# A change to a kernel

A Trainium2 kernel in raw Bass. Each change is traced through the code before it is run; then its result is given, and at the end why.

## The inputs

From the reference program:

~~~python
D_MODEL = 1024
BATCH = 1
SEQ = 512
DEPTH = 1
MEM_LEN = 256
EPS = 1e-6
POOL_WINDOWS = (2, 4, 8, 16)
POOL_GROUPS = len(POOL_WINDOWS)
POOL_GROUP_DIM = D_MODEL // 8
POOL_WIDTH = POOL_GROUPS * POOL_GROUP_DIM
MAX_WINDOW = max(POOL_WINDOWS)
SWA_HEAD_DIM = 64
SWA_HEADS = D_MODEL // SWA_HEAD_DIM
SWA_KV_HEADS = 2
SWA_GROUP = SWA_HEADS // SWA_KV_HEADS
SWA_WIDTH = SWA_HEADS * SWA_HEAD_DIM
SWA_KV_WIDTH = SWA_KV_HEADS * SWA_HEAD_DIM
WINDOW = 128
BLOCK = 128
ROPE_THETA = 10000.0
MEM_HEADS = 4
MEM_HEAD_DIM = D_MODEL // 8
MEM_WIDTH = MEM_HEADS * MEM_HEAD_DIM
N_BRANCHES = 3
IN_WIDTH = POOL_WIDTH + SWA_WIDTH + 2 * SWA_KV_WIDTH + MEM_WIDTH + N_BRANCHES * D_MODEL
PEER_HEADS = 8
N_KEYS = 128
N_EXPERTS = N_KEYS * N_KEYS
PEER_KEY_DIM = 256
PEER_HALF = PEER_KEY_DIM // 2
PEER_TOPK = 16
PEER_CHUNK = 128
NEG_INF = -1e30
kernel_name = "hybrid_pool_swa_mem_peer_block"
_drawn_inputs = setup_inputs
def setup_inputs(seed: int = 0) -> dict:
    key = jax.random.key(seed)
    ks = jax.random.split(key, 24)
    L, D = DEPTH, D_MODEL
    nrm = jax.random.normal
    x = nrm(ks[0], (BATCH, SEQ, D), jnp.float32)
    mem = nrm(ks[1], (BATCH, MEM_LEN, D), jnp.float32)
    positions = (jnp.arange(SEQ, dtype=jnp.int32)[None, :]
                 + jax.random.randint(ks[2], (BATCH, 1), 0, 1024, dtype=jnp.int32))
    return {
        "x": x,
        "mem": mem,
        "positions": positions,
        "norm1_g": 1.0 + 0.05 * nrm(ks[3], (L, D), jnp.float32),
        "mem_norm_g": 1.0 + 0.05 * nrm(ks[4], (L, D), jnp.float32),
        "w_in": nrm(ks[5], (L, D, IN_WIDTH), jnp.float32) * D ** -0.5,
        "w_pool": nrm(ks[6], (L, POOL_GROUPS, POOL_GROUP_DIM, POOL_GROUP_DIM), jnp.float32) * POOL_GROUP_DIM ** -0.5,
        "pool_scale": 1.0 + 0.1 * nrm(ks[7], (L, POOL_WIDTH), jnp.float32),
        "attn_sinks": 0.5 * nrm(ks[8], (L, SWA_HEADS), jnp.float32),
        "w_mem_kv": nrm(ks[9], (L, D, 2 * MEM_WIDTH), jnp.float32) * D ** -0.5,
        "w_branch_pool": nrm(ks[10], (L, POOL_WIDTH, D), jnp.float32) * POOL_WIDTH ** -0.5,
        "w_branch_swa": nrm(ks[11], (L, SWA_WIDTH, D), jnp.float32) * SWA_WIDTH ** -0.5,
        "w_branch_mem": nrm(ks[12], (L, MEM_WIDTH, D), jnp.float32) * MEM_WIDTH ** -0.5,
        "w_out": nrm(ks[13], (L, D, D), jnp.float32) * D ** -0.5,
        "norm2_g": 1.0 + 0.05 * nrm(ks[14], (L, D), jnp.float32),
        "peer_w_q": nrm(ks[15], (L, D, PEER_HEADS * PEER_KEY_DIM), jnp.float32) * D ** -0.5,
        "peer_sub_keys": nrm(ks[16], (L, PEER_HEADS, 2, N_KEYS, PEER_HALF), jnp.float32) * PEER_HALF ** -0.5,
        "peer_u": nrm(ks[17], (L, N_EXPERTS, D), jnp.float32) * D ** -0.5,
        "peer_v": nrm(ks[18], (L, N_EXPERTS, D), jnp.float32) * 0.5,
        "final_norm_g": 1.0 + 0.05 * nrm(ks[19], (D,), jnp.float32),
    }
def setup_inputs(seed=0):
    import zlib
    import numpy as np
    out = dict(_drawn_inputs(seed))
    spreads = {}
    factors = {'mem_norm_g': 3.722, 'attn_sinks': 8.0}
    for name, (base, spread) in spreads.items():
        noise = np.random.default_rng([zlib.crc32(name.encode()), seed]).standard_normal(out[name].shape)
        drawn = base * np.exp(spread * noise) if base else spread * noise
        out[name] = __import__('jax').numpy.asarray(drawn.astype(out[name].dtype))
    for name, factor in factors.items():
        out[name] = (out[name] * factor).astype(out[name].dtype)
    return out
~~~

## The kernel

This version passes the check below. Parts that the changes do not touch are left out, as marked.

~~~python
import math
from contextlib import ExitStack
import concourse.bass as bass
import numpy as np
from concourse import mybir
T, D, P = 512, 1024, 128
TT, KC = T // P, D // P
M = 256
MT = M // P
TD = T - P
DENSE = slice(P, T)
HEAD, WINDOW = 64, 128
POOL_WINDOWS = (2, 4, 8, 16)
PAD = max(POOL_WINDOWS)
PEER_H, TOPK, NKEYS = 8, 16, 128
HK = PEER_H * TOPK
NEXP = NKEYS * NKEYS
NI = NEXP // P
NEG = -1e30
BELOW = -3.0e38
EPS = 1e-6
# ... lines 22 to 27 stand in the diff
S_EV = S_U + NI
CHUNKS = S_EV + NI
RAW = 4
Q_ORDER = [q // 2 + 4 * (q % 2) for q in range(8)]
R_KM, R_K, R_V, R_POOL, R_Q, R_QM, R_PQ, R_U = 0, 4, 5, 6, 10, 18, 22, 38
I_PLAIN, I_GATES = 60, 48
I_SPREAD = 2
# ... lines 35 to 65 left out
def build(nc, dram, out):
    f32, f32r, f16, u32, i32 = (mybir.dt.float32, mybir.dt.float32r, mybir.dt.float16,
                                mybir.dt.uint32, mybir.dt.int32)
    ACT, ALU, AX = mybir.ActivationFunctionType, mybir.AluOpType, mybir.AxisListType
    with ExitStack() as ctx:
# ... lines 71 to 94 left out
        ident = keep("ident", [P])
        gains = keep("gains", [3, KC])
        pscale = keep("pscale", [4])
        sinks = keep("sinks", [16])
# ... lines 99 to 105 left out
        mx = keep("mx", [8])
        mcap = keep("mcap", [8])
        negm = keep("negm", [8])
        sdiff = keep("sdiff", [8])
        sexp = keep("sexp", [8])
        rsum = keep("rsum", [8])
        den = keep("den", [8])
        rinv = keep("rinv", [8])
# ... lines 114 to 127 left out
        mask = a("mask", [2, 2 * WINDOW])
        kdup = a("kdup", [2, WINDOW + T])
        v_sb = a("v_sb", [2, TT, HEAD])
# ... lines 131 to 134 left out
        qr = a("qr", [2, T])
# ... lines 136 to 138 left out
        probT = a("probT", [2, T])
        g = Place(y.at)
        mg_hi = g("mg_hi", [KC, T], f32r)
        mg_lo = g("mg_lo", [KC, T], f32r)
        sg = g("sg", [3, T])
        part = g("part", [3, T])
# ... lines 145 to 152 left out
        prob = (prob0, prob1)
# ... lines 154 to 197 left out
        both01 = ctx.enter_context(nc.psum_tensor("both01", [P, 1024], f32))
        bank = [both01[:, 0:512], both01[:, 512:1024]]
# ... lines 200 to 205 left out
        hi_ready, lo_ready, chunk_used = sem("hi_ready"), sem("lo_ready"), sem("chunk_used")
        value_lo_ready = sem("value_lo_ready")
        proj_read = sem("proj_read")
# ... lines 209 to 219 left out
        swapped, rotated = sem("swapped"), sem("rotated")
        k_ready, v_ready, v_turned = sem("k_ready"), sem("v_ready"), sem("v_turned")
        pooled, mixed = sem("pooled"), sem("mixed")
        y_hi, y_lo = sem("y_hi"), sem("y_lo")
        scored, score_read, capped = sem("scored"), sem("score_read"), sem("capped")
        expd, prob_ready = sem("expd"), sem("prob_ready")
        probT_done, probT_read = sem("probT_done"), sem("probT_read")
        attended = sem("attended")
        gated, branch_read = sem("gated"), sem("branch_read")
        merged, merged_hi, merged_lo = sem("merged"), sem("merged_hi"), sem("merged_lo")
# ... lines 230 to 374 left out
        def _(pool):
            step = Steps(pool, pool_step)
            step(pool.memset(ident[:, :], 0.0))
            pool.affine_select(out=ident[:, :], in_=ident[:, :], compare_op=ALU.not_equal, fill=1.0,
                               base=0, pattern=[[-1, P]], channel_multiplier=1).then_inc(consts, 1)
            step(pool.memset(mask[:, :, :], 0.0))
            for f in range(2):
                step(pool.affine_select(out=mask[:, f, :], in_=mask[:, f, :], compare_op=ALU.is_ge, fill=NEG,
                                        base=WINDOW, pattern=[[-1, 2 * WINDOW]], channel_multiplier=1))
                step(pool.affine_select(out=mask[:, f, :], in_=mask[:, f, :], compare_op=ALU.is_ge, fill=NEG,
                                        base=-1, pattern=[[1, 2 * WINDOW]], channel_multiplier=-1))
            step(pool.affine_select(out=mask[:, 0, :], in_=mask[:, 0, :], compare_op=ALU.is_ge, fill=NEG,
                                    base=-WINDOW, pattern=[[1, 2 * WINDOW]], channel_multiplier=0))
# ... lines 388 to 393 left out
            def low(n, k, pieces=1):
                pool.wait_ge(hi_ready, n + 1)
                for at in range(0, D, D // pieces):
                    cols = slice(at, at + D // pieces)
# ... lines 398 to 425 left out
        def _(pe):
            passes = ((w_hi, 0), (w_hi, 1), (w_lo, 0))
            def chunk(n):
                pe.wait_ge(lo_ready, n + 1)
            def product(dst, slot, rhs, k0=0, k1=KC, r0=0, used=True, before=None):
                for k in range(k0, k1):
                    if before is not None:
                        before(k)
                    for wi, (w, low) in enumerate(passes):
                        last = pe.matmul(dst, w[:, slot, k * P:(k + 1) * P], rhs[low][:, r0 + k - k0, :],
                                         start=(k == k0 and wi == 0), stop=(k == k1 - 1 and wi == 2))
                if used:
                    last.then_inc(chunk_used, 1)
                return last
            def dense_product(dst, n, slot):
# ... lines 441 to 449 left out
                last.then_inc(chunk_used, 1)
            hT = (hT_hi, hT_lo)
            memT = (memT_hi, memT_lo)
            yT = (yT_hi, yT_lo)
            def project(n, rn, rhs, cols=T, strict=False, before=None):
                chunk(n)
                if strict:
                    pe.wait_ge(proj_read, rn)
                elif rn >= 2:
                    pe.wait_ge(proj_read, rn - 1)
                product(bank[0 if strict else rn % 2][:, 0:cols], n % 2, rhs, before=before)
            def turn(src, tok_ready, base, k, first=False):
                if k >= 4 or not first:
                    pe.wait_ge(turned_lo, base + max(k - 3, 0))
# ... lines 464 to 469 left out
            def split_ready(base):
                return lambda k: pe.wait_ge(turned_lo, base + k + 1)
# ... lines 472 to 483 left out
            for q in range(4):
# ... lines 485 to 492 left out
                last.then_inc(chunk_used, 1)
# ... lines 494 to 497 left out
            def turn_values():
                pe.wait_ge(proj_read, R_V + 1)
                for t in range(TT):
                    last = pe.transpose(bank[5][:, t * P:(t + 1) * P], vT[:, t * P:(t + 1) * P], ident[:, :])
                last.then_inc(v_turned, 1)
            def mix(gi):
                pe.wait_ge(pooled, gi + 1)
                if gi >= 2:
                    pe.wait_ge(y_lo, gi - 1)
                pe.matmul(bank[6 + gi % 2][:, :], wpool[:, gi, :], ub[:, PAD:], start=True,
                          stop=True).then_inc(mixed, 1)
            for gi in range(4):
                project(S_POOL + gi, R_POOL + gi, hT)
                if gi == 0:
                    turn_values()
                else:
                    mix(gi - 1)
# ... lines 515 to 545 stand in the diff
                    for n in (2 * j, 2 * j + 1):
                        for half in range(2):
# ... lines 548 to 553 stand in the diff
                    for n in (2 * j, 2 * j + 1):
                        for half in range(2):
                            last = pe.matmul(bank[1][:, n * P:(n + 1) * P], vm[:, half, u * P:(u + 1) * P],
                                             probT[:, j, (n % 2 * 2 + half) * P:(n % 2 * 2 + half + 1) * P],
                                             start=(half == 0), stop=(half == 1))
                last.then_inc(attended, 1)
            pe.wait_ge(vm_read, 1)
            pe.wait_ge(v_ready, 1)
            pe.wait_ge(k_ready, 1)
            for u in range(8):
                kv = u % 2
                pe.wait_ge(rotated, 1 + u + 1)
                if u >= 1:
                    pe.wait_ge(score_read, 4 * u)
                for n in range(TT):
                    for h in range(2):
                        last = pe.matmul(bank[2 + 2 * h + n // 2][:, n % 2 * 2 * WINDOW:(n % 2 + 1) * 2 * WINDOW],
                                         qr[h * HEAD:(h + 1) * HEAD, u % 2, n * P:(n + 1) * P],
                                         kdup[h * HEAD:(h + 1) * HEAD, kv, n * P:n * P + 2 * WINDOW],
                                         start=True, stop=True)
                        if n % 2:
                            last.then_inc(scored, 1)
# ... lines 576 to 583 stand in the diff
                for n in range(TT):
                    last = pe.matmul(mem_scores(u, n), qr[:, u % 2, n * P:(n + 1) * P], kmT[:, u, :],
# ... lines 586 to 615 stand in the diff
                        before(t)
                    for w, low_l in ((w_hi, 0), (w_lo, 0), (w_hi, 1)):
                        for half in range(2):
                            last = pe.matmul(bank[2 * t + half][:, :], lhs[low_l][:, t * P:(t + 1) * P],
                                             w[:, slot, half * 512:(half + 1) * 512],
                                             start=first and low_l == 0 and w is w_hi, stop=final and low_l == 1)
                    if final and t < TT - 1:
# ... lines 623 to 637 stand in the diff
            def next_turn(k):
                if k + 4 < KC:
                    turn(x2n, MT + TT + 1, 2 * KC, k + 4)
                pe.wait_ge(turned_lo, 2 * KC + k + 1)
            def queries(c0, dc, before=None):
                rn = R_PQ + dc
                chunk(c0 + (S_PQ + dc))
                pe.wait_ge(proj_read, c0 + (rn - 1))
                product(bank[rn % 2][:, :], (S_PQ + dc) % 2, hT, before=before)
            def sub_scores(c0, dc):
                b = dc % 2
                pe.wait_ge(proj_read, c0 + (R_PQ + dc + 1))
                pe.wait_ge(sub_read, c0 + (dc + 1))
# ... lines 651 to 662 left out
            def experts(i0, di):
                n, rn = S_U + di, R_U + di
                pe.wait_ge(proj_read, rn - 1 + i0)
# ... lines 666 to 695 left out
            def weigh(i0, di, first=False, final=False):
# ... lines 697 to 705 left out
                for t in range(1, TT):
                    if first and t == TT - 1:
                        pe.wait_ge(proj_read, R_U + NI)
# ... lines 709 to 723 left out
                last.then_inc(chunk_used, 1)
# ... lines 725 to 732 left out
        def _(act):
# ... lines 734 to 736 left out
            def split(base, loop=0):
                slot = base % RAW
                act.wait_ge(raw_loaded[slot], loop * (16 // RAW) + (base // RAW + 1) * 16)
                if base >= 2:
                    act.wait_ge(chunk_used, loop + (base - 1))
                act.activation(w_hi[:, base % 2, :], raw[:, slot, :], ACT.Copy).then_inc(hi_ready, 1)
# ... lines 743 to 748 left out
            act.activation(std[:, 0:MT], ssum[:, 0:MT], ACT.Sqrt, scale=1.0 / D,
                           bias=eps[:, :]).then_inc(std_ready, 1)
# ... lines 751 to 753 left out
            for k in range(KC):
                act.wait_ge(turned, k + 1)
                act.activation(memT_hi[:, k, :], bank[k][:, 0:M], ACT.Copy,
                               scale=gains[:, 1, k:k + 1]).then_inc(turned_hi, 1)
            def deviation(dst, src, t, col):
                step(act.activation(dst[:, t, :], src[:, t, :], ACT.Square, accum_out=ssum[:, col:col + 1]))
                act.activation(std[:, col:col + 1], ssum[:, col:col + 1], ACT.Sqrt, scale=1.0 / D,
                               bias=eps[:, :]).then_inc(std_ready, 1)
            def turn_high(gain, base, k):
                act.wait_ge(turned, base + k + 1)
                act.activation(hT_hi[:, k, :], bank[4 + k % 4][:, :], ACT.Copy,
                               scale=gains[:, gain, k:k + 1]).then_inc(turned_hi, 1)
# ... lines 766 to 768 left out
            for h in range(4):
# ... lines 770 to 772 left out
                act.wait_ge(chunk_used, S_KM + h + 1)
                split(S_KM + h + 2)
                act.activation(kmT[:, h, :], bank[(R_KM + h) % 2][:, 0:M], ACT.Copy).then_inc(proj_read, 1)
# ... lines 776 to 786 left out
            act.activation(sinT[:, :], sinT[:, :], ACT.Sin, scale=freq[:, 1:2]).then_inc(sines, 1)
            def swap(j, rn, n):
                act.wait_ge(chunk_used, n + 1)
# ... lines 790 to 795 left out
                last.then_inc(swapped, 1)
# ... lines 797 to 799 left out
            act.wait_ge(chunk_used, S_V + 1)
            act.wait_ge(proj_read, R_K + 1)
            act.activation(vT[:, :], bank[R_V % 2][:, :], ACT.Copy).then_inc(proj_read, 1)
# ... lines 803 to 809 left out
            def place_values():
                act.wait_ge(v_turned, 1)
                vb = bank[5][:, :].rearrange("p (t c) -> p t c", t=TT)
                for kv in range(2):
                    last = act.activation(v_sb[:, kv, :, :], vb[:, :, kv * HEAD:(kv + 1) * HEAD], ACT.Copy)
                last.then_inc(v_ready, 1)
            def mix_high(gi):
                act.wait_ge(mixed, gi + 1)
                act.activation(yT_hi[:, gi, :], bank[6 + gi % 2][:, :], ACT.Copy,
                               scale=pscale[:, gi:gi + 1]).then_inc(y_hi, 1)
            for gi in range(4):
                split(S_POOL + gi + 2)
                if gi == 0:
                    double_keys()
                if gi == 1:
                    place_values()
                if gi >= 1:
                    mix_high(gi - 1)
# ... lines 828 to 845 stand in the diff
                                   ACT.Copy).then_inc(probT_read, 1)
# ... lines 847 to 896 stand in the diff
                act.wait_ge(x2_ready, t + 1)
                deviation(x2n, x_sb, t, t)
            split(S_OUT + KC - 1 + 2)
            for k in range(KC):
                turn_high(2, 2 * KC, k)
            with act.Fori(0, 2 * PEER_H - 4 + 1, 4) as c0:
                for dc in range(4):
                    base = S_PQ + dc
                    act.wait_ge(chunk_used, base + 1 + c0)
                    split(base + 2, loop=c0)
                    act.activation(qs[:, dc % 2, :], bank[(R_PQ + dc) % 2][:, :], ACT.Copy).then_inc(proj_read, 1)
            def gelu(i0, di, j0):
                base = S_U + di
                split(base + 2, loop=i0)
                act.wait_ge(chunk_used, base + 1 + i0)
# ... lines 912 to 914 left out
                act.activation(abuf[:, di % 4, :], bank[6 + (R_U + di) % 2][:, 0:TD],
                               ACT.Gelu_apprx_tanh).then_inc(proj_read, 1)
                if di % 2:
                    at = di % 4 // 2
                    act.wait_ge(proj_read, i0 + (R_U + di + 1))
# ... lines 920 to 928 left out
            act.activation(FV[:, :, :], FV[:, :, :], ACT.Exp).then_inc(exp_final, 1)
# ... lines 930 to 932 left out
            def gates_out(b0, first=False):
                for half in range(2):
                    if not first:
                        act.wait_ge(g_stored[half], b0 * (4 * 16))
                    for k in range(PER):
                        di = half * PER + k
                        gelu(b0 * (2 * PER) + I_PLAIN, di, b0 * PER + I_PLAIN // 2)
                        for b in range(2):
                            act.wait_ge(gate_mm, b0 * (4 * PER) + (2 * di + b + 1))
                            t0 = k * TOK_I + b * TOK_I // 2
                            act.activation(gstage[:, half, :, t0:t0 + TOK_I // 2].rearrange("p i t -> p t i"),
                                           bank[2 + b][:, :].rearrange("p (t i) -> p t i", i=NKEYS),
                                           ACT.Copy, scale=1.0 / GATE_SCALE).then_inc(gate_read, 1)
# ... lines 946 to 948 left out
            def weigh_high(i0, di):
                act.wait_ge(weighted, i0 + (di + 1))
                act.activation(wT_hi[:, di % 2, :], wf[:, di % 2, :], ACT.Copy).then_inc(weighted_hi, 1)
# ... lines 952 to 972 left out
            for t in range(TT):
                act.wait_ge(x3_ready, t + 1)
                step(act.activation(junk[:, :], x_sb[:, t, :], ACT.Square, accum_out=ssum[:, t:t + 1]))
                act.activation(std[:, t:t + 1], ssum[:, t:t + 1], ACT.Sqrt, scale=1.0 / D,
                               bias=eps[:, :]).then_inc(final_std, 1)
        @block.vector
        def _(dve):
# ... lines 980 to 984 left out
            def normalise(dst, src, t, col):
                dve.tensor_scalar(dst[:, t, :], src[:, t, :], rstd[:, col:col + 1], None, ALU.mult).then_inc(normed, 1)
# ... lines 987 to 991 left out
            for k in range(KC):
                dve.wait_ge(turned_hi, k + 1)
                dve.scalar_tensor_tensor(out=memT_lo[:, k, :], in0=bank[k][:, 0:M],
                                         scalar=gains[:, 1, k:k + 1], in1=memT_hi[:, k, :].bitcast(f32),
                                         op0=ALU.mult, op1=ALU.subtract).then_inc(turned_lo, 1)
# ... lines 997 to 1010 left out
            for made, (dst, quarter) in enumerate(((sinT, 0.0), (cosT, 0.25))):
# ... lines 1012 to 1016 left out
                step(dve.scalar_tensor_tensor(out=posf, in0=turns, scalar=-c3, in1=dst[:, :], op0=ALU.mult, op1=ALU.add))
                step(dve.tensor_scalar(turns, posf, quarter * two_pi, limit, ALU.add, ALU.min))
                dve.tensor_scalar(dst[:, :], turns, -limit, None, ALU.max).then_inc(angles, 1)
                dve.wait_ge(angles, made + 1)
            dve.wait_ge(consts, 2)
            for gi, w in enumerate(POOL_WINDOWS):
                last = dve.tensor_scalar(rcnt[:, gi, :], rcnt[:, gi, :], float(w), None, ALU.min)
            step(last)
            step(dve.reciprocal(rcnt[:, :, :], rcnt[:, :, :]))
            def turn_low(gain, base):
                for k in range(KC):
                    dve.wait_ge(turned_hi, base + k + 1)
                    dve.scalar_tensor_tensor(out=hT_lo[:, k, :], in0=bank[4 + k % 4][:, :],
                                             scalar=gains[:, gain, k:k + 1], in1=hT_hi[:, k, :].bitcast(f32),
                                             op0=ALU.mult, op1=ALU.subtract).then_inc(turned_lo, 1)
            turn_low(0, KC)
            dve.wait_ge(sines, 2)
            def rotate_bank(j, rn, dst):
                dve.wait_ge(swapped, j + 1)
                dve.tensor_tensor(dst, bank[rn % 2 if j < 3 else 0][:, :], cosT[:, :], ALU.mult).then_inc(proj_read, 1)
            def rotate(j, rn, dst, bank_done=False):
                if not bank_done:
                    rotate_bank(j, rn, dst)
                step(dve.tensor_tensor(swp[:, :], swp[:, :], sinT[:, :], ALU.mult))
                dve.tensor_tensor(dst, dst, swp[:, :], ALU.add).then_inc(rotated, 1)
            rotate(0, R_K, k_rot[:, :])
            def window(gi):
                dve.wait_ge(chunk_used, S_POOL + gi + 1)
                if gi == 0:
                    dve.wait_ge(proj_read, R_V + 1)
                if gi >= 1:
                    dve.wait_ge(pooled, gi)
                dve.tensor_copy(sA[:, PAD:], bank[(R_POOL + gi) % 2][:, :]).then_inc(proj_read, 1)
                dve.wait_ge(proj_read, R_POOL + gi + 1)
                if gi >= 1:
                    dve.wait_ge(mixed, gi)
                step(dve.tensor_scalar(ub[:, PAD:], sA[:, PAD:], -1.0, None, ALU.mult))
# ... lines 1054 to 1062 left out
                dve.tensor_tensor(ub[:, PAD:2 * PAD], dst[:, PAD:2 * PAD], ub[:, PAD:2 * PAD],
                                  ALU.add).then_inc(pooled, 1)
            def mix_low(gi):
                dve.wait_ge(y_hi, gi + 1)
                dve.scalar_tensor_tensor(out=yT_lo[:, gi, :], in0=bank[6 + gi % 2][:, :],
                                         scalar=pscale[:, gi:gi + 1], in1=yT_hi[:, gi, :].bitcast(f32),
                                         op0=ALU.mult, op1=ALU.subtract).then_inc(y_lo, 1)
            for gi in range(4):
                window(gi)
                if gi >= 1:
                    mix_low(gi - 1)
            rotate(1, R_Q, qr[:, 0, :])
            mix_low(3)
            def outputs_low(row, made):
                dve.wait_ge(y_hi, made)
                dve.tensor_tensor(yT_lo[:, row, :], bank[1][:, :], yT_hi[:, row, :].bitcast(f32),
# ... lines 1079 to 1121 stand in the diff
                    last = dve.reduce_max(mx[:, n:n + 1], mem_scores(u, n), AX.X)
                step(last)
                dve.wait_ge(probT_done, 28 if u == 0 else 32 + 2 * (u - 1))
                dve.tensor_scalar(negm[:, 0:TT], mx[:, 0:TT], -(P ** -0.5), None, ALU.mult).then_inc(capped, 1)
                if u == 0:
                    outputs_low(8 + 7, 12)
                dve.wait_ge(score_read, 32 + 4 * (u + 1))
                dve.wait_ge(prob_ready, 32 + 4 * u)
                step(dve.reciprocal(rinv[:, 0:TT], rsum[:, 0:TT]))
                for n in range(TT):
                    dve.tensor_scalar(prob[u % 2][:, n, 0, :], prob[u % 2][:, n, 0, :], rinv[:, n:n + 1], None,
                                      ALU.mult).then_inc(prob_ready, 1)
                if u >= 1:
                    outputs_low(4 + u - 1, 12 + u)
            outputs_low(4 + 3, 16)
            dve.sem_inc(branch_read, 3)
            first_step, per_turn = step.value, 1
            with dve.Fori(0, KC) as c:
# ... lines 1140 to 1146 stand in the diff
                dve.tensor_tensor(part[:, 0, :], part[:, 0, :], part[:, 1, :], ALU.add).then_inc(merged, 1)
                dve.wait_ge(merged_hi, c + 1)
                dve.tensor_tensor(mg_lo[:, bass.ds(c, 1), :], part[:, 0:1, :],
                                  mg_hi[:, bass.ds(c, 1), :].bitcast(f32), ALU.subtract).then_inc(merged_lo, 1)
                dve.wait_ge(merged_lo, c + 1)
                assert step.made == per_turn
            step.value = first_step + per_turn * KC
            for t in range(TT):
                if t < TT - 1:
                    dve.wait_ge(summed, t + 1)
                else:
                    dve.wait_ge(chunk_used, S_PQ)
                for half in range(2):
                    cols = slice(half * 512, (half + 1) * 512)
                    last = dve.tensor_tensor(x_sb[:, t, cols], x_sb[:, t, cols], bank[2 * t + half][:, :], ALU.add)
# ... lines 1162 to 1189 left out
            dve.wait_ge(proj_read, R_U)
# ... lines 1191 to 1197 left out
            def expert_dot(k0, dk):
                slot = dk % SLOTS
                dve.wait_ge(gathered[slot], k0 * (16 // SLOTS) + (dk // SLOTS + 1) * 16)
# ... lines 1201 to 1339 left out
            def weigh(i0, di, first=False):
# ... lines 1341 to 1344 left out
                if not first:
                    dve.wait_ge(chunk_used, i0 + (S_EV + di - 1))
                tiles = "p (b t) -> p b t"
                dve.tensor_tensor(wf[:, di % 2, :].rearrange(tiles, b=BLOCKS),
                                  a_in[:, di % 8, :].rearrange(tiles, b=BLOCKS),
                                  g_in[:, di // GROUP, :, di % GROUP, :], ALU.mult).then_inc(weighted, 1)
                dve.wait_ge(hi_ready, i0 + (S_EV + di + 1))
                if first:
                    dve.wait_ge(chunk_used, S_EV + di - 1)
                dve.tensor_tensor(w_lo[:, di % 2, :], raw[:, (S_EV + di) % RAW, :], w_hi[:, di % 2, :].bitcast(f32),
                                  ALU.subtract).then_inc(value_lo_ready, 1)
                dve.wait_ge(weighted_hi, i0 + (di + 1))
                dve.tensor_tensor(wT_lo[:, di % 2, :], wf[:, di % 2, :], wT_hi[:, di % 2, :].bitcast(f32),
                                  ALU.subtract).then_inc(weighted_lo, 1)
# ... lines 1359 to 1384 left out
            dve.tensor_tensor(x_sb[:, 0, :], x_sb[:, 0, :], both01[:, :], ALU.add).then_inc(x3_ready, 1)
            for t in range(1, TT):
                if t < TT - 1:
                    dve.wait_ge(summed, TT - 1 + t)
                else:
                    dve.wait_ge(chunk_used, CHUNKS)
                for half in range(2):
                    cols = slice(half * 512, (half + 1) * 512)
                    last = dve.tensor_tensor(x_sb[:, t, cols], x_sb[:, t, cols], bank[2 * t + half][:, :], ALU.add)
                last.then_inc(x3_ready, 1)
            for t in range(TT):
                dve.wait_ge(final_std, t + 1)
                step(dve.reciprocal(rstd[:, t:t + 1], std[:, t:t + 1]))
                dve.scalar_tensor_tensor(out=x_sb[:, t, :], in0=x_sb[:, t, :], scalar=rstd[:, t:t + 1],
                                         in1=gfin[:, :], op0=ALU.mult, op1=ALU.mult).then_inc(final_ready, 1)
def layout(inputs):
# ... lines 1401 to 1404 left out
    k0 = q0 + swa_w
# ... lines 1406 to 1408 left out
    def cols(w, idx):
        w = w[:, idx]
        return w.reshape(-1, P, P).transpose(1, 0, 2).reshape(P, -1)
    chunks = [cols(w_kv, slice(h * P, (h + 1) * P)) for h in range(4)]
    vals = w_kv[:, 4 * P:].reshape(KC, P, T)
    chunks += [vals[2 * q:2 * q + 2].transpose(1, 0, 2).reshape(P, D) for q in range(4)]
    chunks.append(cols(w_in, slice(k0, k0 + P)))
    chunks.append(cols(w_in, slice(v0, v0 + P)))
    chunks += [cols(w_in, slice(gi * P, (gi + 1) * P)) for gi in range(4)]
    chunks += [cols(w_in, slice(q0 + c * P, q0 + (c + 1) * P)) for c in Q_ORDER]
    chunks += [cols(w_in, slice(m0 + h * P, m0 + (h + 1) * P)) for h in range(4)]
    pm = np.concatenate([f("w_branch_pool")[0], f("w_branch_mem")[0]], axis=0)
    sw = f("w_branch_swa")[0].reshape(8, P, D)[Q_ORDER].reshape(D, D)
# ... lines 1422 to 1429 stand in the diff
    stream = np.concatenate([np.stack(chunks), u, f("peer_v")[0].reshape(NI, P, D),
                             f("peer_u")[0].reshape(NI, P, D)], axis=0)
    assert stream.shape == (CHUNKS + NI, P, D)
    half = HEAD // 2
    inv = (10000.0 ** (-np.arange(half, dtype=np.float64) / half)).astype(np.float32)
    sign = np.where(np.arange(P) % HEAD < half, -1.0, 1.0).astype(np.float32)
    freq = np.stack([inv[np.arange(P) % half], sign], axis=1)
    gains = np.stack([f(n)[0].reshape(KC, P).T for n in ("norm1_g", "mem_norm_g", "norm2_g")], axis=1)
    return {
# ... lines 1439 to 1442 left out
        "sinks": f("attn_sinks").reshape(8, 2)[Q_ORDER].reshape(1, 16),
# ... lines 1444 to 1464 left out
~~~

## The check

Each version is built for the chip and then run in the instruction-level simulator with its race detector on. The run must end, and the outputs must be finite and agree with the reference within bounds. A version can fail by a data race, a semaphore race, a deadlock, NaN or inf, wrong values, a read of memory that it has not written, or a refusal by the build. The simulator fills memory that was never written with NaN and refuses most reads of bytes that still belong to an earlier tile. The race detector takes semaphore waits and drains, with what follows from them, as order. Queue order serves between TensorE's matmuls and transposes, except in the row-tile case below; on another engine it does not order a compute instruction's write after an earlier compute instruction's read, whatever the distance. It also counts as data races, when nothing orders them, two engines on one PSUM bank and 32-partition quadrant, reads included; two matmuls from different row tiles of one tiling mode into one bank and quadrant; and two Pool instructions in which different Q7 cores both read or both write the same 16 partitions, the cores being counted from each operand's start partition. A wait on an engine's compute instruction covers its earlier compute instructions. Most reads of SBUF or PSUM bytes last written under another tensor's name are refused, padding included.

## Change 1, to the kernel above

~~~diff
--- before.py
+++ after.py
@@ -22,6 +22,7 @@
 S_KM, S_VM, S_K, S_V, S_POOL = 0, 4, 8, 9, 10
 S_Q, S_QM, S_GATE = 14, 22, 26
 GATE_CHUNKS = 5
+GATE_BANKS, BRANCH_BANKS = (0, 2, 3), (1, 5, 4)
 S_OUT = S_GATE + GATE_CHUNKS * KC
 S_PQ = S_OUT + KC
 S_U = S_PQ + 2 * PEER_H
@@ -515,31 +516,49 @@
             for u in range(2):
                 project(S_Q + u, R_Q + u, hT)
             mix(3)
-            def window_values(u):
+            def query_part(n, rn, swaps, k0, k1):
+                if k0 == 0:
+                    chunk(n)
+                    pe.wait_ge(proj_read, rn)
+                    if swaps is not None:
+                        pe.wait_ge(swapped, swaps)
+                for k in range(k0, k1):
+                    for wi, (w, low) in enumerate(passes):
+                        last = pe.matmul(bank[0][:, :], w[:, n % 2, k * P:(k + 1) * P], hT[low][:, k, :],
+                                         start=(k == 0 and wi == 0), stop=(k == KC - 1 and wi == 2))
+                if k1 == KC:
+                    last.then_inc(chunk_used, 1)
+            def window_values(u, *query):
                 kv = u % 2
-                for n in range(TT + 1):
-                    if n < TT:
-                        pe.wait_ge(prob_ready, 4 * u + n + 1)
-                        if 4 * u + n >= 2:
-                            pe.wait_ge(probT_read, 4 * u + n - 1)
+                def turn_block(n):
+                    pe.wait_ge(prob_ready, 4 * u + n + 1)
+                    if 4 * u + n >= 2:
+                        pe.wait_ge(probT_read, 4 * u + n - 1)
+                    for h in range(2):
+                        for half in range(n == 0, 2):
+                            last = pe.transpose(bank[6 + n % 2][:, (2 * h + half) * P:(2 * h + half + 1) * P],
+                                                prob[u % 2][:, n, h, half * P:(half + 1) * P], ident[:, :])
+                    last.then_inc(probT_done, 1)
+                def value_block(n):
+                    pe.wait_ge(probT_read, 4 * u + n + 1)
+                    first = int(n == 0)
+                    for half in range(first, 2):
                         for h in range(2):
-                            for half in range(n == 0, 2):
-                                last = pe.transpose(bank[6 + n % 2][:, (2 * h + half) * P:(2 * h + half + 1) * P],
-                                                    prob[u % 2][:, n, h, half * P:(half + 1) * P], ident[:, :])
-                        last.then_inc(probT_done, 1)
-                    if n == 0 and u >= 1:
+                            last = pe.matmul(bank[1][h * HEAD:(h + 1) * HEAD, n * P:(n + 1) * P],
+                                             v_sb[:, kv, n - 1 + half, :],
+                                             probT[:, n % 2, (2 * h + half) * P:(2 * h + half + 1) * P],
+                                             start=(half == first), stop=(half == 1))
+                    return last
+                for j in range(2):
+                    turn_block(2 * j)
+                    turn_block(2 * j + 1)
+                    query_part(*query, 4 * j, 4 * j + 4)
+                    if j == 0 and u >= 1:
                         pe.wait_ge(y_lo, 4 + u)
-                    if n >= 1:
-                        pe.wait_ge(probT_read, 4 * u + n)
-                        first = int(n == 1)
-                        for half in range(first, 2):
-                            for h in range(2):
-                                last = pe.matmul(bank[1][h * HEAD:(h + 1) * HEAD, (n - 1) * P:n * P],
-                                                 v_sb[:, kv, n - 2 + half, :],
-                                                 probT[:, (n - 1) % 2, (2 * h + half) * P:(2 * h + half + 1) * P],
-                                                 start=(half == first), stop=(half == 1))
+                    value_block(2 * j)
+                    last = value_block(2 * j + 1)
                 last.then_inc(attended, 1)
-            def memory_values(u):
+            def memory_values(u, between):
                 for j in range(2):
                     pe.wait_ge(prob_ready, 32 + 4 * u + 2 * j + 2)
                     pe.wait_ge(probT_read, 32 + 2 * u + j - 1)
@@ -548,6 +567,7 @@
                             last = pe.transpose(bank[6 + j][:, (n % 2 * 2 + half) * P:(n % 2 * 2 + half + 1) * P],
                                                 prob[u % 2][:, n, 0, half * P:(half + 1) * P], ident[:, :])
                     last.then_inc(probT_done, 1)
+                between()
                 pe.wait_ge(y_lo, 12 + u)
                 for j in range(2):
                     pe.wait_ge(probT_read, 32 + 2 * u + j + 1)
@@ -576,8 +596,13 @@
                 if u == 1:
                     pe.wait_ge(y_lo, 4)
                 if u >= 1:
-                    window_values(u - 1)
-                project(S_Q + u + 2, R_Q + u + 2, hT, strict=(u > 0))
+                    window_values(u - 1, S_Q + u + 2, R_Q + u + 2, 1 + u + 2 if u < 7 else None)
+                else:
+                    project(S_Q + u + 2, R_Q + u + 2, hT)
+            def branch_gate(c0, dc, b):
+                n = S_GATE + GATE_CHUNKS * dc + b
+                chunk(c0 * GATE_CHUNKS + n)
+                product(bank[GATE_BANKS[b]][:, :], n % 2, hT)
             for u in range(4):
                 pe.wait_ge(proj_read, R_QM + u + 1)
                 pe.wait_ge(score_read, 32 if u < 2 else 32 + 4 * (u - 1))
@@ -586,30 +611,41 @@
                                      start=True, stop=True)
                     if n % 2:
                         last.then_inc(scored, 1)
-                if u in (1, 2):
-                    project(S_QM + u + 1, R_QM + u + 1, hT, strict=True)
                 if u == 0:
-                    window_values(7)
+                    window_values(7, S_QM + 2, R_QM + 2, None)
+                elif u == 1:
+                    memory_values(0, lambda: query_part(S_QM + 3, R_QM + 3, None, 0, KC))
+                elif u == 2:
+                    pe.wait_ge(proj_read, R_QM + 4)
+                    memory_values(1, lambda: branch_gate(0, 0, 0))
                 else:
-                    memory_values(u - 1)
-            memory_values(3)
-            with pe.Fori(0, KC - 2 + 1, 2) as c0:
+                    pe.wait_ge(score_read, 44)
+                    memory_values(2, lambda: branch_gate(0, 0, 1))
+            memory_values(3, lambda: branch_gate(0, 0, 2))
+            def branches(c0, dc, before=None):
+                n = S_GATE + GATE_CHUNKS * dc + 3
+                if before is None:
+                    pe.wait_ge(branch_read, c0 * 3 + (3 * dc + 3))
+                else:
+                    before()
+                chunk(c0 * GATE_CHUNKS + n)
+                product(bank[5][:, :], n % 2, yT, 0, 8, 8)
+                chunk(c0 * GATE_CHUNKS + (n + 1))
+                if dc == 0:
+                    pe.wait_ge(y_lo, 16)
+                product(bank[1][:, :], (n + 1) % 2, yT, 0, 4, 0, used=False)
+                product(bank[4][:, :], (n + 1) % 2, yT, 4, 8, 4)
+            def gates_and_branches(c0, dc):
+                for b in range(3):
+                    if b == 0:
+                        pe.wait_ge(gated, c0 * 3 + (3 * dc + 3))
+                    branch_gate(c0, dc, b)
+                branches(c0, dc)
+            branches(0, 0, before=lambda: pe.wait_ge(score_read, 48))
+            gates_and_branches(0, 1)
+            with pe.Fori(2, KC - 2 + 1, 2) as c0:
                 for dc in range(2):
-                    for b in range(3):
-                        n = S_GATE + GATE_CHUNKS * dc + b
-                        chunk(c0 * GATE_CHUNKS + n)
-                        if b == 0:
-                            pe.wait_ge(gated, c0 * 3 + (3 * dc + 3))
-                        if b == 1 and dc == 0:
-                            pe.wait_ge(y_lo, 16)
-                        product(bank[b][:, :], n % 2, hT)
-                    n = S_GATE + GATE_CHUNKS * dc + 3
-                    pe.wait_ge(branch_read, c0 * 3 + (3 * dc + 3))
-                    chunk(c0 * GATE_CHUNKS + n)
-                    product(bank[3][:, :], n % 2, yT, 0, 4, 0, used=False)
-                    product(bank[4][:, :], n % 2, yT, 4, 8, 4)
-                    chunk(c0 * GATE_CHUNKS + (n + 1))
-                    product(bank[5][:, :], (n + 1) % 2, yT, 0, 8, 8)
+                    gates_and_branches(c0, dc)
             def spread_sum(slot, lhs, first, final, before=None, order=range(TT)):
                 for t in order:
                     if before is not None:
@@ -623,15 +659,15 @@
                         last.then_inc(summed, 1)
                 last.then_inc(chunk_used, 1)
             def bank_free(t):
+                if t == 1:
+                    pe.wait_ge(gated, 3 * KC + 3)
                 if t == 0:
-                    pe.wait_ge(gated, 3 * KC + 3)
-                if t == 1:
                     pe.wait_ge(branch_read, 3 * KC + 3)
             for k in range(KC):
                 chunk(S_OUT + k)
                 pe.wait_ge(merged_lo, k + 1)
                 spread_sum((S_OUT + k) % 2, (mg_hi[:, k, :], mg_lo[:, k, :]), k == 0, k == KC - 1,
-                           before=bank_free if k == 0 else None, order=(3, 0, 1, 2) if k == 0 else range(TT))
+                           before=bank_free if k == 0 else None, order=(3, 1, 0, 2) if k == 0 else range(TT))
             pe.wait_ge(x2_ready, TT)
             for k in range(4):
                 turn(x2n, MT + TT + 1, 2 * KC, k)
@@ -828,18 +864,16 @@
             split(S_Q + 2)
             swap(1, R_Q, S_Q)
             mix_high(3)
-            def next_q(n, ahead=True):
-                if ahead:
-                    split(S_Q + n + 3)
+            def next_q(n):
                 if n + 1 < 8:
                     swap(2 + n, R_Q + n + 1, S_Q + n + 1)
                 else:
                     act.wait_ge(chunk_used, S_Q + n + 2)
                     act.activation(qr[:, (n + 1) % 2, :], bank[0][:, :], ACT.Copy).then_inc(proj_read, 1)
-            def turn_probs(count, made):
-                for n in range(count):
+            def turn_probs(count, made, first_n=0):
+                for n in range(first_n, count):
                     act.wait_ge(probT_done, made + n + 1)
-                    first = int(count == TT and n == 0)
+                    first = int(made < 32 and n == 0)
                     blocks = "p (h f q) -> p h f q"
                     act.activation(probT[:, n % 2, :].rearrange(blocks, h=2, f=2)[:, :, first:, :],
                                    bank[6 + n % 2][:, :].rearrange(blocks, h=2, f=2)[:, :, first:, :],
@@ -847,50 +881,56 @@
             def outputs_high(row, made):
                 act.wait_ge(attended, made)
                 act.activation(yT_hi[:, row, :], bank[1][:, :], ACT.Copy).then_inc(y_hi, 1)
+            next_q(0)
             for u in range(8):
-                next_q(u)
                 if u >= 1:
-                    turn_probs(TT, 4 * (u - 1))
-                    outputs_high(8 + u - 1, u)
+                    turn_probs(2, 4 * (u - 1))
+                split(S_Q + u + 3)
                 act.wait_ge(capped, u + 1)
+                act.activation(sexp[:, :], sdiff[:, :], ACT.Exp)
                 pr = prob[u % 2]
                 for n in range(TT):
                     for h in range(2):
-                        act.activation(pr[:, n, h, :], pr[:, n, h, :], ACT.Exp, scale=HEAD ** -0.5,
-                                       bias=negm[:, 2 * n + h:2 * n + h + 1],
-                                       accum_out=rsum[:, 2 * n + h:2 * n + h + 1])
-                act.activation(sexp[:, :], sdiff[:, :], ACT.Exp).then_inc(expd, 1)
+                        last = act.activation(pr[:, n, h, :], pr[:, n, h, :], ACT.Exp,
+                                              bias=negm[:, 2 * n + h:2 * n + h + 1],
+                                              accum_out=rsum[:, 2 * n + h:2 * n + h + 1])
+                    if n % 2:
+                        last.then_inc(expd, 1)
+                    if n == 1 and u >= 1:
+                        turn_probs(TT, 4 * (u - 1), first_n=2)
+                next_q(u + 1)
+                if u >= 1:
+                    outputs_high(8 + u - 1, u)
             for u in range(4):
-                if u == 0:
-                    next_q(8)
-                    turn_probs(TT, 4 * 7)
-                    outputs_high(8 + 7, 8)
+                turn_probs(2, 28 if u == 0 else 32 + 2 * (u - 1))
+                split(S_Q + 8 + u + 3)
                 act.wait_ge(capped, 8 + u + 1)
                 for n in range(TT):
                     act.activation(prob[u % 2][:, n, 0, :], mem_scores(u, n), ACT.Exp, scale=P ** -0.5,
                                    bias=negm[:, n:n + 1], accum_out=rsum[:, n:n + 1]).then_inc(score_read, 1)
-                if u in (1, 2):
-                    next_q(8 + u, ahead=False)
-                if u >= 1:
-                    turn_probs(2, 32 + 2 * (u - 1))
-                    if u < 3:
-                        split(S_Q + 8 + u + 3)
-                    outputs_high(4 + u - 1, 8 + u)
+                if u == 0:
+                    turn_probs(TT, 28, first_n=2)
+                if u < 2:
+                    next_q(9 + u)
+                outputs_high(8 + 7 if u == 0 else 4 + u - 1, 8 + u)
             turn_probs(2, 32 + 2 * 3)
+            split(S_GATE + 3)
             outputs_high(4 + 3, 12)
             act.sem_inc(gated, 3)
-            with act.Fori(0, KC - 4 + 1, 4) as c0:
-                for dc in range(4):
-                    for q in range(GATE_CHUNKS):
-                        base = S_GATE + GATE_CHUNKS * dc + q
-                        split(base + 2, loop=c0 * GATE_CHUNKS)
-                        if q == 0:
-                            act.wait_ge(branch_read, c0 * 3 + (3 * dc + 3))
-                        if q < 3:
-                            act.wait_ge(chunk_used, c0 * GATE_CHUNKS + (base + 1))
-                            act.activation(sg[:, q, :], bank[q][:, :], ACT.Sigmoid).then_inc(gated, 1)
-                    act.wait_ge(merged, c0 + (dc + 1))
-                    act.activation(mg_hi[:, bass.ds(c0 + dc, 1), :], part[:, 0:1, :], ACT.Copy).then_inc(merged_hi, 1)
+            for c in range(KC):
+                base = S_GATE + GATE_CHUNKS * c
+                for q in range(GATE_CHUNKS):
+                    if c == 0 and q == 0:
+                        split(S_GATE + 4)
+                    if c > 0 or q > 2:
+                        split(base + q + 2)
+                    if q == 0:
+                        act.wait_ge(branch_read, 3 * c + 3)
+                    if q < 3:
+                        act.wait_ge(chunk_used, base + q + 1)
+                        act.activation(sg[:, q, :], bank[GATE_BANKS[q]][:, :], ACT.Sigmoid).then_inc(gated, 1)
+                act.wait_ge(merged, c + 1)
+                act.activation(mg_hi[:, c:c + 1, :], part[:, 0:1, :], ACT.Copy).then_inc(merged_hi, 1)
             for k in range(KC - 1):
                 split(S_OUT + k + 2)
             for t in range(TT):
@@ -1079,43 +1119,40 @@
                                   ALU.subtract).then_inc(y_lo, 1)
             for u in range(8):
                 pr = prob[u % 2]
-                pair = [b[:, :].rearrange("p (n h) -> p n h", h=2) for b in (mx, mcap, sdiff)]
+                turned_q = (2 + u, R_Q + u + 1, qr[:, (u + 1) % 2, :])
                 if u >= 2:
                     dve.wait_ge(probT_done, 4 * (u - 1))
                 for b in range(4):
                     j, h = b // 2, b % 2
                     dve.wait_ge(scored, 4 * u + b + 1)
-                    seen = mask[:, :, :] if j == 0 else mask[:, 1:2, :].broadcast_to([P, 2, 2 * WINDOW])
-                    dve.tensor_tensor(pr[:, 2 * j:2 * j + 2, h, :],
-                                      bank[2 + 2 * h + j][:, :].rearrange("p (n k) -> p n k", n=2), seen,
-                                      ALU.add).then_inc(score_read, 1)
-                turned_q = (2 + u, R_Q + u + 1, qr[:, (u + 1) % 2, :])
-                if u < 7:
-                    rotate_bank(*turned_q)
-                for b in range(4):
-                    j, h = b // 2, b % 2
-                    if b == 0:
-                        dve.wait_ge(score_read, 4 * (u + 1))
-                    last = dve.reduce_max(pair[0][:, 2 * j:2 * j + 2, h:h + 1], pr[:, 2 * j:2 * j + 2, h, :], AX.X)
-                step(last)
+                    for n in (2 * j, 2 * j + 1):
+                        last = dve.tensor_tensor_reduce(
+                            pr[:, n, h, :], bank[2 + 2 * h + j][:, n % 2 * 2 * WINDOW:(n % 2 + 1) * 2 * WINDOW],
+                            mask[:, min(n, 1), :], HEAD ** -0.5, sinks[:, 2 * u + h:2 * u + h + 1], ALU.add, ALU.max,
+                            mcap[:, 2 * n + h:2 * n + h + 1])
+                    last.then_inc(score_read, 1)
+                    if b == 0 and u < 7:
+                        rotate_bank(*turned_q)
+                dve.wait_ge(score_read, 4 * (u + 1))
                 snk = sinks[:, 2 * u:2 * u + 2].unsqueeze(1).broadcast_to([P, TT, 2])
-                step(dve.scalar_tensor_tensor(out=pair[1], in0=pair[0], scalar=HEAD ** -0.5, in1=snk,
-                                              op0=ALU.mult, op1=ALU.max))
                 dve.tensor_scalar(negm[:, :], mcap[:, :], -1.0, None, ALU.mult)
-                dve.tensor_tensor(pair[2], snk, pair[1], ALU.subtract).then_inc(capped, 1)
+                dve.tensor_tensor(sdiff[:, :].rearrange("p (n h) -> p n h", h=2), snk,
+                                  mcap[:, :].rearrange("p (n h) -> p n h", h=2), ALU.subtract).then_inc(capped, 1)
                 if u < 7:
                     dve.wait_ge(proj_read, R_Q + u + 2)
                     rotate(*turned_q, bank_done=True)
+                for j in range(2):
+                    cols = slice(4 * j, 4 * j + 4)
+                    dve.wait_ge(expd, 2 * u + j + 1)
+                    step(dve.tensor_tensor(den[:, cols], rsum[:, cols], sexp[:, cols], ALU.add))
+                    step(dve.reciprocal(rinv[:, cols], den[:, cols]))
+                    for n in (2 * j, 2 * j + 1):
+                        for h in range(2):
+                            last = dve.tensor_scalar(pr[:, n, h, :], pr[:, n, h, :],
+                                                     rinv[:, 2 * n + h:2 * n + h + 1], None, ALU.mult)
+                        last.then_inc(prob_ready, 1)
                 if u >= 1:
                     outputs_low(8 + u - 1, 4 + u)
-                dve.wait_ge(expd, u + 1)
-                step(dve.tensor_tensor(den[:, :], rsum[:, :], sexp[:, :], ALU.add))
-                step(dve.reciprocal(rinv[:, :], den[:, :]))
-                for n in range(TT):
-                    for h in range(2):
-                        last = dve.tensor_scalar(pr[:, n, h, :], pr[:, n, h, :],
-                                                 rinv[:, 2 * n + h:2 * n + h + 1], None, ALU.mult)
-                    last.then_inc(prob_ready, 1)
             for u in range(4):
                 for n in range(TT):
                     dve.wait_ge(scored, 32 + 2 * u + n // 2 + 1)
@@ -1140,7 +1177,7 @@
                 step.value, step.made = c * per_turn + first_step, 0
                 dve.wait_ge(gated, c * 3 + 6)
                 dve.wait_ge(chunk_used, c * GATE_CHUNKS + (S_GATE + GATE_CHUNKS))
-                for q, b in enumerate((3, 5, 4)):
+                for q, b in enumerate(BRANCH_BANKS):
                     dve.tensor_tensor(part[:, q, :], sg[:, q, :], bank[b][:, :], ALU.mult).then_inc(branch_read, 1)
                 dve.wait_ge(branch_read, c * 3 + 6)
                 step(dve.tensor_tensor(part[:, 1, :], part[:, 1, :], part[:, 2, :], ALU.add))
@@ -1422,8 +1459,8 @@
     for c in range(KC):
         for b in range(3):
             chunks.append(cols(w_in, slice(g0 + b * D + c * P, g0 + b * D + (c + 1) * P)))
+        chunks.append(cols(sw, slice(c * P, (c + 1) * P)))
         chunks.append(cols(pm, slice(c * P, (c + 1) * P)))
-        chunks.append(cols(sw, slice(c * P, (c + 1) * P)))
     chunks += list(f("w_out")[0].reshape(KC, P, D))
     chunks += [cols(f("peer_w_q")[0], slice(c * P, (c + 1) * P)) for c in range(2 * PEER_H)]
     u = f("peer_u")[0].reshape(NI, P, KC, P).transpose(0, 3, 2, 1).reshape(NI, P, D)
~~~

### Trace

1. The hunks in order.
- Constants: gate products go to banks 0, 2, 3 and branch products to 1, 5, 4.
- PE: `query_part` splits a query projection into bank 0 in two halves. `window_values` works in pairs of blocks, and `memory_values` takes a callback.
- PE: gate products of c=0 move into the memory heads. `branches` and `gates_and_branches` peel c=0 and 1, and the Fori starts at 2.
- PE: `bank_free` swaps t=0 and t=1.
- ACT: `next_q`, `split`, `turn_probs`, `sexp` and the `expd` increments are reordered. The gate loop is unrolled.
- DVE: `tensor_tensor_reduce` replaces add, max and cap. Normalisation runs in two halves and `outputs_low` moves later. Branch banks are remapped.
- Layout: the `sw` and `pm` chunks swap.

2. Query into bank 0. At PE u, the call passes `S_Q + u + 2, R_Q + u + 2, 1 + u + 2`. For u=1, bank 0 holds rn R_Q+2, but bank 1 held R_Q+1. Who still reads bank 0? In general, rn R_Q+u+1 is read by ACT `swap(2+u)`, giving swapped u+3, and by DVE `rotate_bank`, giving proj_read R_Q+u+2. Correction for u=1: R_Q=10, so rn 12 is the product at u=0 and the new one is rn 13. The previous product at u=1 is R_Q+u+1=12, in bank 0, which agrees. proj_read 13 and swapped 4 are awaited. For u=6 the wait is swapped 9, given by `swap(8)`. For u=7 the bank holds S_QM, read by ACT `next_q(7)`, whose increment makes proj_read R_Q+9. The old `R_Q+1` contents of bank 1 are covered by the same proj_read 13 before the first `value_block`.

3. Does the split query hang? ACT u ends with `next_q(u+1)`, which waits chunk_used S_Q+u+3, the product of PE iteration u. Its second half follows `turn_block(2)` and `(3)`, which need prob_ready 4u from DVE u-1 and probT_read 4(u-1)+2 from `turn_probs(2, ...)` at the start of ACT u. The first half needs DVE's `rotate_bank` of u, which waits swapped u+3 from `next_q(u)` at the end of ACT u-1. For u=0 it is the `next_q(0)` before the loop. Values need y_lo 4+(u-1), given at the end of DVE u-1 from y_hi of ACT u-1. Every edge goes backwards.

4. Can `turn_probs(..., first_n=2)` in the middle of ACT u hang? It waits probT_done 4(u-1)+3, reached after value blocks 0 and 1. Those need probT_read 4(u-1)+2 and the query's first half. DVE u gave `capped` and rotate before waiting on expd, so nothing needs exp n=2,3 first. probT[0] is rewritten only after `turn_block(2)`, behind `value_block(0)` on PE. The `first` test `made < 32 and n == 0` skips only the unwritten half for windows.

5. Splits. ACT gives S_Q+3..S_Q+10 in the head loop, then S_QM+3, S_GATE, +1, +2 in the memory loop, then +3 and +4. At c=0, q=3 and 4 give +5 and +6; c=1 starts at +7; c=7, q=4 gives S_OUT+1. The old code resumes at S_OUT+2, so there is no gap or repeat. split(S_GATE+2) in ACT u=3 waits chunk_used S_GATE+1, from gate 0 in PE u=2. split(S_GATE+3) needs gate 1, in PE u=3. split(S_GATE+4) needs gate 2, inside `memory_values(3)`. Gate 2 needs only split +2, already made. No cycle.

6. DVE scores. `tensor_tensor_reduce` takes one PSUM and one SBUF input, adds the mask, scales by 1/8, and reduces with max from the sink into mcap. Exp loses its scale to match, and mask index `min(n, 1)` matches the old selection. The operands obey the one-PSUM-input rule; the Trainium skill does not describe this builder's arguments. mcap is read after `score_read` 4(u+1), whose last increment is the last reduction. pr is rewritten after probT_done 4(u-1). mcap, negm and sdiff are rewritten after later `step` and expd waits.

7. Is sexp safe without its own increment? It precedes the Exp carrying `expd`, and a wait on an engine's compute instruction covers its earlier compute instructions. DVE j=0 waits expd 2u+1 (n=0,1 done), j=1 waits 2u+2. Columns 4j..4j+3 are n=2j,2j+1 for both heads. ACT's next rsum and sexp writes follow capped u+2, behind DVE's reads.

8. qr slots. `rotate_bank` writes qr[(u+1)%2] after scored 4u+1, so head u-1's reads are done. `next_q(7)` writes slot 0 after chunk_used S_Q+9, behind scores of u=6; `next_q(8)` likewise. `next_q(9)` and `(10)` wait S_QM+3 and S_QM+4, behind memory scores 0 and 1. PE waits proj_read R_QM+u+1, met in sequence. The wait inside `swap` protecting swp is left out, but DVE gives rotated u+3 before expd, so such a wait is met.

9. Early gates. Bank 0 waits proj_read R_QM+4, ACT's read of S_QM+3. Bank 2 waits score_read 44, so memory heads 0 to 2 are read. Does head 3 lie in banks 2 and 3? The definition of `mem_scores` is left out. The waits (32 for u<2, then 32+4(u-1)) show double buffering; heads 0 and 2 in 2,3 and heads 1 and 3 in 4,5 would suit. This rests on an unprinted line. Branch products into 5 and 4 wait score_read 48, and bank 1 waits y_lo 16.

10. Branch operands. `sw` is now chunk n=3 with yT rows 8..15 in bank 5; memory_values(3) waited y_lo 15, covering row 15's count of 12. `pm` follows, rows 0..3 to bank 1 and 4..7 to bank 4. DVE's order (1, 5, 4) pairs pool, swa, mem with sg 0, 1, 2. The layout swap matches. chunk_used rises once per chunk.

11. Loop counts. c=0 makes gated 3+3=6 and branch_read 6; `gates_and_branches(0,1)` waits 6 and 6. Fori takes c0=2,4,6; c=2 waits 9, and c=7 waits 24. 5·c0 is even, so weight slots agree. ACT c waits branch_read 3c+3 before overwriting sg. Its c=0 writes to the overlay region follow attended 12 and DVE's `sem_inc(branch_read, 3)`, as before.

12. Output. t=3 uses 6,7. t=1 uses 2,3 after gated 27. t=0 uses 0,1 after branch_read 27, bank 0 covered by gated. t=2 uses 4,5 after both. Closed.

13. Mid-query groups do not disturb other sums: `start` for bank 0 is only at k=0, and interleaved matmuls use banks 6, 7 and 1. On bank 1, the two h groups occupy different quadrants, and an earlier column block has finished before the next start.

14. No fault follows from the printed lines. The riskiest access is the gate product into bank 2 while memory head 3 is live, closed by `pe.wait_ge(score_read, 44)` provided head 3 uses the other pair. The other reservation is the fused reduction's exact acceptance. The forecast is a pass.

Verdict before the run: it passes the check (chance of passing: 81 in 100).

### Result

The version passed the check. It also gave the right result on a Trainium2 chip.

## Why change 1 passed

A near version failed with a data race:

~~~text
PsumBankConflict: PSUM bank conflict (core 0): DVE READ(both01) and the earlier Activation READ(both01) both use PSUM bank 1, partitions 0-31, and nothing orders them: the earlier instruction is Activation instruction #76 and engine DVE is only synchronized with Activation instructions through #74.
Prior Instruction I-5104 : ACT Activation out=[dt.float32@swp_93_set+16384:[[512, 32], [1, 512]]] in=[dt.float32@both01_set+512:[[1024, 32], [1, 512]], 0, 1, 0] func=ActivationFunctionType.Copy 
[cut]
~~~

From that version to this one (the hunks that bear on the fault; 6 others are left out):

~~~diff
--- before.py
+++ after.py
@@ -1075,7 +1073,7 @@
             dve.wait_ge(sines, 2)
             def rotate_bank(j, rn, dst):
+                dve.wait_ge(swapped, j + 1)
                 dve.tensor_tensor(dst, bank[rn % 2 if j < 3 else 0][:, :], cosT[:, :], ALU.mult).then_inc(proj_read, 1)
             def rotate(j, rn, dst, bank_done=False):
-                dve.wait_ge(swapped, j + 1)
                 if not bank_done:
                     rotate_bank(j, rn, dst)
@@ -1123,7 +1121,4 @@
                 pr = prob[u % 2]
                 turned_q = (2 + u, R_Q + u + 1, qr[:, (u + 1) % 2, :])
-                if u < 7:
-                    dve.wait_ge(chunk_used, S_Q + u + 2)
-                    rotate_bank(*turned_q)
                 if u >= 2:
                     dve.wait_ge(probT_done, 4 * (u - 1))
@@ -1137,4 +1132,6 @@
                             mcap[:, 2 * n + h:2 * n + h + 1])
                     last.then_inc(score_read, 1)
+                    if b == 0 and u < 7:
+                        rotate_bank(*turned_q)
                 dve.wait_ge(score_read, 4 * (u + 1))
                 snk = sinks[:, 2 * u:2 * u + 2].unsqueeze(1).broadcast_to([P, TT, 2])
~~~

The easiest place to break is the query bank, where ACT's `swap` and DVE's `rotate_bank` both read the same product. `dve.wait_ge(swapped, j + 1)`, the first line of `rotate_bank`, puts DVE's read after ACT's.

In the near version that wait stood in `rotate`, after the early `rotate_bank(*turned_q)`, which waited only for `chunk_used, S_Q + u + 2`. That orders DVE after PE, not after ACT. The message has ACT reading bank 1 into `swp` and DVE reading it unordered. The likely pair is head u=0: j=2, rn=R_Q+1=11, and since j<3 bank 11 % 2 = 1. From u=1 on bank 0 is used. The earlier products, for R_K=4 and R_Q=10, are read from bank 0, and DVE read them through `rotate`, which waited first.

The wait closes no cycle: `swapped` reaches u+3 in `next_q(u)`, called before the loop for u=0 and in ACT's pass u-1 otherwise. The kernel before the change had the same wait in `rotate_bank`.

The deciding rule is in the check and the message: two engines on one PSUM bank and quadrant need an order, reads included. The Trainium skill's PSUM page agrees, reporting a collision for a ScalarE read with a VectorE read on chip.

The trace in hindsight. The forecast was right. Step 3 comes nearest: it notes that `rotate_bank` "waits swapped u+3", but uses this only against deadlock; no step asks whether ACT's and DVE's reads of the query bank are ordered.

One false wording, in step 3: "ACT u ends with `next_q(u+1)`". For u>=1 `outputs_high(8 + u - 1, u)` follows it; the argument stands. The semaphore counts and split indices recounted agree.

Step 9 rests on the unprinted `mem_scores`, step 8 on the left-out body of `swap`, and step 11 on the left-out layout of the overlay. The pass settles in the simulator that head 3 does not clash with the gate in bank 2, and that the build accepts `tensor_tensor_reduce`; the chip run gave the right result too.

To carry over. When a PSUM read is moved earlier out of a helper, check that the wait ordering it after another engine's read of the same bank moves with it; a wait on the producing matmul does not order the two readers.
